# A change to a kernel

A Trainium2 kernel in raw Bass. Each change is traced through the code before it is run; then its result is given, and at the end why.

## The inputs

From the reference program:

~~~python
D_MODEL = 1024
BATCH = 1
SEQ = 512
DEPTH = 2
MEM_LEN = 256
SB_HEADS = 8
SB_HEAD_DIM = 64
SB_WIDTH = SB_HEADS * SB_HEAD_DIM
SB_BLOCK = 128
GDN_HEADS = 4
GDN_HEAD_DIM = 128
GDN_WIDTH = GDN_HEADS * GDN_HEAD_DIM
GDN_CHUNK = 64
CONV_WIDTH = 4
MIX_WIDTH = SB_WIDTH + GDN_WIDTH
OFF_SB = 3 * SB_WIDTH
OFF_GQKV = OFF_SB + 3 * GDN_WIDTH
OFF_GZ = OFF_GQKV + GDN_WIDTH
OFF_GA = OFF_GZ + GDN_HEADS
N_IN = OFF_GA + GDN_HEADS
XATTN_HEADS = 4
XATTN_HEAD_DIM = D_MODEL // XATTN_HEADS
D_FF = 2816
RMS_EPS = 1e-6
L2_EPS = 1e-6
F32 = jnp.float32
HEAD_DIM = 64
D_MIX = D_MODEL
N_HEADS_FOX = D_MIX // (2 * HEAD_DIM)
N_HEADS_DIL = D_MIX // (2 * HEAD_DIM)
D_FOX = N_HEADS_FOX * HEAD_DIM
D_DIL = N_HEADS_DIL * HEAD_DIM
N_IN_2 = 4 * D_FOX + N_HEADS_FOX + 4 * D_DIL
PLE_DIM = 256
ROPE_THETA = 500000.0
ROPE_DIM = HEAD_DIM // 4
DILATED_PATTERNS = ((128, 1), (512, 4), (2048, 16))
BLOCK = 128
EPS = 1e-6
NEG = -1e30
FORGET_BIAS_INIT = 3.0
_drawn_inputs = setup_inputs
def setup_inputs(seed=0):
    out = dict(first_inputs(seed))
    for name, value in second_inputs(seed + 1).items():
        if name != "x":
            out[name + "_2"] = value
    return out
def setup_inputs(seed=0):
    import zlib
    import numpy as np
    out = dict(_drawn_inputs(seed))
    spreads = {}
    factors = {'ffn1_norm': 4.939,
     'sb_out_norm': 4.295,
     'gdn_out_norm': 6.884,
     'xattn_norm': 8.0,
     'mem_norm': 8.0,
     'ffn2_norm': 7.545,
     'final_norm': 3.119,
     'norm_g_2': 3.229,
     'b_f_2': 47.808,
     'qk_norm_g_2': 5.925,
     'ple_norm_g_2': 12.395}
    for name, (base, spread) in spreads.items():
        noise = np.random.default_rng([zlib.crc32(name.encode()), seed]).standard_normal(out[name].shape)
        drawn = base * np.exp(spread * noise) if base else spread * noise
        out[name] = jnp.asarray(drawn.astype(out[name].dtype))
    for name, factor in factors.items():
        out[name] = (out[name] * factor).astype(out[name].dtype)
    return out
~~~

## The kernel

This version passes the check below. Parts that the changes do not touch are left out, as marked.

~~~python
import numpy as np
import concourse.bass as bass
from concourse import mybir
F32 = mybir.dt.float32
F32R = mybir.dt.float32r
I32 = mybir.dt.int32
ALU = mybir.AluOpType
ACT = mybir.ActivationFunctionType
AX = mybir.AxisListType
P = 128
D = 1024
S = 512
# ... lines 13 to 16 left out
F = 2816
# ... lines 18 to 23 left out
GD_HEADS, GD_DIM = 4, 128
XA_HEADS, XA_DIM = 4, 256
HEADS2, DIM2 = 8, 64
ROPE_DIM, ROPE_THETA = 16, 500000.0
LEVELS = 7
HALF = P // 2
# ... lines 30 to 40 left out
    at, off = {}, 0
    for name, n in parts:
        at[name] = (off, n)
# ... lines 44 to 54 left out
def constants():
    c = np.zeros((P, N_CON), np.float32)
    def put(name, a):
        at, n = CON[name]
        c[:, at:at + n] = a
    r = np.arange(P)
    row, col = r[:, None], r[None, :]
# ... lines 62 to 70 left out
        at = CON["levels"][0] + n * HALF
        c[:, at:at + HALF] = (i // (2 * b) == j // (2 * b)) & (i // b % 2 == 1) & (j // b % 2 == 0)
    at = CON["levels"][0] + (LEVELS - 1) * HALF
    c[:, at:at + HALF] = i == j
    half = ROPE_DIM // 2
# ... lines 76 to 92 left out
        at = CON["dilated"][0] + (TB - 1 - n) * P
# ... lines 94 to 97 left out
class Signal:
    def __init__(self, k, name, count):
        self.sem, self.base = k.semaphore(name), k.claim(name, count)
    def at(self, n):
        return self.sem, self.base + n
# ... lines 103 to 116 left out
    runs = []
# ... lines 118 to 123 left out
class Kernel:
    RAWS, HIGHS, BANKS = 3, 2, 4
    PARTS = (4, 2)
    def __init__(self, nc, slabs):
# ... lines 128 to 131 left out
        keep = self.keep
# ... lines 133 to 155 left out
        self.ps = nc.alloc_psum_tensor("banks", [P, 8, S], F32)
# ... lines 157 to 161 left out
        self.bank_free = nc.alloc_semaphore("bank_free")
# ... lines 163 to 165 left out
        self.sums = nc.alloc_semaphore("sums_added")
# ... lines 167 to 198 left out
    def at(self, name, shape, offset, dt=F32):
        return self.nc.alloc_sbuf_tensor_at(name, shape, dt, offset=offset)
    def scratch(self, name, shape, offset, dt=F32):
        return self.at(name, shape, self.region + offset, dt)
    def keep(self, name, shape, dt=F32):
        t = self.at(name, shape, self.top, dt)
        self.top += -(-int(np.prod(shape[1:])) * 4 // 32) * 32
        return t
    def claim(self, what, n=1):
        at = self.counts.get(what, 0)
# ... lines 209 to 211 left out
        at, size = CON[name]
# ... lines 213 to 237 left out
    def load(self, sp, g):
        if g < len(self.order):
# ... lines 240 to 242 left out
            to, of = self.raw[:, g % self.RAWS, 0:w], self.slabs[at][:, 0:w]
            if half:
                to = to.rearrange("p (s w) -> p s w", s=2)
                of = self.slabs[at:at + 2, :, half[0] * w // 2:(half[0] + 1) * w // 2].rearrange("s p w -> p s w")
# ... lines 247 to 255 left out
    def low(self, dve, g):
        if g < len(self.order):
            w = self.order[g][1]
            dve.wait_ge(self.hi_ready, g + 1)
            self.nc.vector.tensor_tensor(self.wl[:, g % self.RAWS, 0:w], self.raw[:, g % self.RAWS, 0:w],
                                         self.wh[:, g % self.HIGHS, 0:w].bitcast(F32), ALU.subtract) \
                .then_inc(self.split_done, 1)
# ... lines 263 to 266 left out
        ins = self.nc.vector.tensor_tensor(self.wl[:, g % self.RAWS, t], self.raw[:, g % self.RAWS, t],
                                           self.wh[:, g % self.HIGHS, t].bitcast(F32), ALU.subtract)
        if half:
            ins.then_inc(self.split_done, 1)
    def weights(self, g):
        return lambda at, n=P: (self.wh[:, g % self.HIGHS, at:at + n], self.wl[:, g % self.RAWS, at:at + n])
# ... lines 273 to 312 left out
class NextX:
# ... lines 314 to 335 left out
    def low(self, dve, c):
        k = self.k
        dve.wait_ge(k.xh_ready, self.x0 + c + 1)
        k.nc.vector.scalar_tensor_tensor(out=self.x[1][:, c, :], in0=k.h[:, c, :], scalar=self.gain[:, c:c + 1],
                                         in1=self.x[0][:, c, :].bitcast(F32), op0=ALU.mult, op1=ALU.subtract) \
            .then_inc(k.x_ready, 1)
# ... lines 342 to 353 left out
    def __init__(self, k, x, columns=False):
        self.k, self.x, self.columns = k, x, columns
# ... lines 356 to 361 left out
        mm = nc.tensor.matmul(k.ps[:, 7, :], k.ones[:], k.sumsq[:], start=True, stop=True)
# ... lines 363 to 476 left out
    def __init__(self, slabs, at, width, moving, evac, kind="pair", extra=None, before=None):
        self.slabs, self.at, self.width, self.moving, self.evac = slabs, at, width, moving, evac
        self.kind, self.extra, self.before = kind, extra, before
class Job:
    def __init__(self, n, sem, value):
        self.n, self.bank, self.sem, self.value = n, n % Kernel.BANKS, sem, value
class Project(Stage):
    def __init__(self, k, runs, x=None, norm=None, sides=(), first=False):
# ... lines 485 to 490 left out
        self.jobs = []
# ... lines 492 to 506 left out
        for jobs in self.jobs[s:]:
# ... lines 508 to 572 left out
    def pair(self, pe, r, s, fresh, early):
        k, w = self.k, self.k.weights(self.g0 + s)
        xh, xl, cols = r.moving
# ... lines 576 to 595 left out
    def tokens(self, pe, r, s):
        k, w = self.k, self.k.weights(self.g0 + s)
        xh, xl, cols = r.moving
        blocks = cols // P
        for tb in range(blocks):
# ... lines 601 to 608 left out
    def wide(self, pe, r, s, i):
        k = self.k
        xh, xl, cols = r.moving
        jobs, second = self.jobs[s + 1 - i % 2], i % 2
        for tb, job in enumerate(jobs):
# ... lines 614 to 627 left out
        job, half = self.jobs[s + 1 - i % 2][0], FC // 2
# ... lines 629 to 636 left out
    def gate(self, pe, r, s, fresh, i):
# ... lines 638 to 640 left out
        jobs = self.jobs[s]
# ... lines 642 to 645 left out
        def gate(out):
# ... lines 647 to 668 left out
class CopyOut(Evacuation):
    def __init__(self, dest, rows, cols=S, scale=None, then=None):
        self.dest, self.rows, self.cols, self.scale, self.then = dest, rows, cols, scale, then
# ... lines 672 to 676 left out
    def vector(self, k, dve, jobs, n, i):
        to, of = self.dest[:, 2 * i + n, 0:self.cols], k.ps[:, jobs[n].bank, 0:self.cols]
# ... lines 679 to 684 left out
class TokensOut(Evacuation):
    def __init__(self, dest, columns):
        self.dest, self.columns = dest, columns
    def vector(self, k, dve, jobs, n, i):
        of = k.ps[:, jobs[n].bank, :].rearrange("p (t c) -> p t c", c=2 * P)
        to = self.dest[:, 2 * n:2 * n + 2, i * 2 * P:(i + 1) * 2 * P]
        r = self.columns[:, 2 * n:2 * n + 2].unsqueeze(2).broadcast_to([P, 2, 2 * P])
        ins = k.nc.vector.tensor_tensor(to, of, r, ALU.mult)
# ... lines 693 to 695 left out
        self.dest, self.columns = dest, columns
    def vector(self, k, dve, jobs, n, i):
        to = self.dest[:, n, i // 2 * S:(i // 2 + 1) * S]
# ... lines 699 to 721 left out
        to = (self.silu, self.hid)[n][:, i % 2, :]
# ... lines 723 to 744 left out
        self.next_x, self.gate, self.product = next_x, gate, product
# ... lines 746 to 792 left out
class LoadX(Stage):
# ... lines 794 to 797 left out
    def sync(self, sp):
        k, (xT, fin, con, par1, par2) = self.k, self.sources
        rows = xT.rearrange("(c p) s -> c p s", p=P)
# ... lines 801 to 861 left out
class Store(Stage):
    def __init__(self, k, out, gated):
        self.k, self.out, self.jobs, self.last = k, out, [jobs[1] for jobs in gated.jobs], gated.jobs[-1]
    def sync(self, sp):
        k, rows = self.k, self.out.rearrange("(c p) s -> c p s", p=P)
# ... lines 867 to 869 left out
        for half in range(2):
            t = slice(half * S // 2, (half + 1) * S // 2)
            sp.wait_ge(k.bank_free, self.last[half].n + 1)
            sp.dma_start(rows[KC - 1][:, t], k.h[:, KC - 1, t]).then_inc(k.stored, 16)
        sp.wait_ge(k.stored, 16 * (KC + 1))
def par1(k, l, name):
    at, n = PAR1[name]
    return k.par1[:, l, at:at + n]
def par2(k, l, name):
    at, n = PAR2[name]
    return k.par2[:, l, at:at + n]
class HeadNorm(Side):
    PAIRS, BUFFERS = 4, 3
    def __init__(self, k, jobs, sq, tables, at):
        self.k, self.jobs, self.sq, self.tables = k, jobs, sq, tables
# ... lines 885 to 910 left out
    def low(self, p):
        return self.sq_lo[p % self.BUFFERS][:]
    def turns(self, p):
        return sum(1 for q in range(p + 1) if self.jobs[q // self.PAIRS][3] is not None)
    def scalar(self, act, s):
        nc, ps = self.k.nc, self.k.ps
        for p, t, a, job in self.turned(s, 3):
# ... lines 918 to 920 left out
            nc.scalar.activation(self.turn_hi[:], a, ACT.Copy).then_inc(self.turn_hi_ready.sem, 1)
        for p, a, job, is_q in self.due(s, 1):
            act.wait_ge(self.k.bank_free, self.of.jobs_before(s))
# ... lines 924 to 929 left out
            nc.scalar.activation(self.sq_hi[:], self.buf(p), ACT.Copy).then_inc(self.hi_ready.sem, 1)
# ... lines 931 to 938 left out
        nc, ps = self.k.nc, self.k.ps
# ... lines 940 to 972 left out
        nc, ps = self.k.nc, self.k.ps
# ... lines 974 to 991 left out
class TokenProducts(Side):
# ... lines 993 to 995 left out
        self.both = k.scratch("token_w", [P, KC, P], offset, F32R)
        self.rows = k.scratch("token_rows", [P, S], offset + 8192)
# ... lines 998 to 1002 left out
        self.rows_ready = Signal(k, "tokenproducts_rows_ready", 1)
        self.turned_ready = Signal(k, "tokenproducts_turned_ready", 1)
        self.copied = Signal(k, "tokenproducts_copied", 1)
    def gpsimd(self, pool):
        pool.wait_ge(self.k.slab_used, self.of.g0)
        self.k.nc.gpsimd.memset(self.both[:].bitcast(F32), 0.0).then_inc(self.zeroed.sem, 1)
    def scalar(self, act, s):
        if s == 0:
            act.wait_ge(*self.zeroed.at(1))
            self.k.nc.scalar.activation(self.both[:, :, 0:8], self.w, ACT.Copy).then_inc(self.hi_ready.sem, 1)
    def vector(self, dve, s):
# ... lines 1014 to 1018 left out
        elif s == 2:
            dve.wait_ge(*self.ready.at(1))
            nc.vector.tensor_tensor(self.rows[:], self.k.ps[:, 6, :], self.k.rstd[:], ALU.mult) \
              .then_inc(self.rows_ready.sem, 1)
# ... lines 1023 to 1025 left out
    def tensor(self, pe, s):
# ... lines 1027 to 1035 left out
        elif s == 4:
            pe.wait_ge(*self.rows_ready.at(1))
# ... lines 1038 to 1041 left out
class ForgetGates(Side):
# ... lines 1043 to 1050 left out
        self.rows_ready = Signal(k, "forgetgates_rows_ready", 1)
# ... lines 1052 to 1059 left out
    def vector(self, dve, s):
# ... lines 1061 to 1070 left out
        elif s == 6:
# ... lines 1072 to 1075 left out
            nc.vector.tensor_copy(copies, a.unsqueeze(2).broadcast_to([P, TB, 3, H])).then_inc(self.soft_ready.sem, 1)
        elif s == 7:
            chain = Chain(dve, self.chained, 4)
            sums = k.ps[:, 6, :]
            dve.wait_ge(*self.rows_ready.at(1))
            to = self.key_sum[:, P:P + S]
            chain(nc.vector.tensor_copy(to, sums))
            for at in (32, 96):
                low = slice(at, at + 32)
                chain(nc.vector.tensor_tensor(to[low], sums[low], to[low].bitcast(F32), ALU.subtract))
            nc.vector.tensor_copy(self.key_sum[:, 0:P], self.key_sum[:, P:2 * P])
    def tensor(self, pe, s):
        if s == 7:
# ... lines 1089 to 1093 left out
            mm.then_inc(self.rows_ready.sem, 1)
class SplitInput(Side):
    def __init__(self, k, src, hi, lo, buf, after):
        self.k, self.src, self.hi, self.lo, self.buf, self.after = k, src, hi, lo, buf, after
# ... lines 1098 to 1102 left out
    def scalar(self, act, s):
        if s == 1:
            act.wait_ge(*self.landed.at(16))
            self.k.nc.scalar.activation(self.hi[:], self.buf[:], ACT.Copy).then_inc(self.hi_ready.sem, 1)
# ... lines 1107 to 1114 left out
UNITS = TB * GD_HEADS
# ... lines 1116 to 1132 left out
        self.sums = Signal(k, "gate_sums", 1)
# ... lines 1134 to 1139 left out
class Mixer(Stage):
# ... lines 1141 to 1145 left out
        at = hbm(STREAM1, l * SLABS1, "gdn")
# ... lines 1147 to 1185 left out
        self.z_ready, self.clamped, self.exp_done = signal("sb_z", pairs), signal("sb_clamped", H), signal("sb_exp", H)
# ... lines 1187 to 1200 left out
        self.kb_ready, self.turned, self.kept = signal("gd_kb", TB), signal("gd_turned", TB), signal("gd_kept", TB)
# ... lines 1202 to 1219 left out
    def of(self, a, c):
# ... lines 1221 to 1239 left out
    def gpsimd(self, pool):
# ... lines 1241 to 1271 left out
        for g in range(2):
            for r in range(2):
                rows, units = self.rows(r), self.group(g)
# ... lines 1275 to 1289 left out
    def rows(self, r):
        return slice(HALF * r, HALF * r + HALF)
# ... lines 1292 to 1302 left out
    def tensor(self, pe):
        k, nc, ps = self.k, self.k.nc, self.k.ps
# ... lines 1305 to 1331 left out
        def values(p):
# ... lines 1333 to 1338 left out
            for b in range(TB):
                n = S - b * P
                for c in range(2):
                    at = KEY_AT[c][b]
                    mm = nc.tensor.matmul(ps[64 * c:64 * c + 64, 2, b * P:S],
                                          v[:, b, (2 * p + c) * SB_DIM:(2 * p + c + 1) * SB_DIM],
                                          self.prob[:, at:at + n], start=b == 0, stop=b == TB - 1,
                                          skip_group_check=True)
# ... lines 1347 to 1368 left out
        for b in (2, 3):
            pe.wait_ge(k.bank_free, self.banks_ready[b])
# ... lines 1371 to 1375 left out
        pe.wait_ge(k.bank_free, self.banks_ready[0])
        v_block(2)
        v_block(3).then_inc(k.slab_used, 1)
        for p in range(self.PAIRS):
            slab_ready(2 * p)
            if p == 0:
                pe.wait_ge(k.bank_free, self.banks_ready[1])
                slab(0, 8, 16)
                pe.wait_ge(k.bank_free, self.v_ready[1])
# ... lines 1385 to 1417 left out
    def tensor_rows(self, pe, c):
# ... lines 1419 to 1432 left out
        if c >= 2:
            pe.wait_ge(*self.kept.at(c - 1))
# ... lines 1435 to 1450 left out
            nc.tensor.transpose(self.bank(grow)[:, h, :], self.heads(4, c)[:, h, :], k.c("ident"))
        pe.wait_ge(*self.kb_ready.at(c + 1))
        for h in range(GD_HEADS):
            mm = nc.tensor.transpose(self.bank(brow)[:, h, :], self.heads(8, c)[:, h, :], k.c("ident"))
# ... lines 1455 to 1461 left out
    def tensor_product(self, pe, n, g):
        nc = self.k.nc
        if n == 0:
            pe.wait_ge(*(self.kept, self.vb_kept)[g].at(3))
# ... lines 1466 to 1469 left out
        units = range(8 * g, 8 * g + 8)
        for u in units:
            for r in range(2):
                rows = self.rows(r)
# ... lines 1474 to 1476 left out
    def tensor_change(self, pe, n, g):
# ... lines 1478 to 1481 left out
        for u in range(8 * g, 8 * g + 8):
            for r in range(2):
                rows = self.rows(r)
                mm = nc.tensor.matmul(self.change_bank(g)[rows, u - 8 * g, :], self.m1[rows, u, :],
                                      self.odd(self.dh[rows, u:u + 1, :], n), start=True, stop=True,
                                      skip_group_check=True)
# ... lines 1488 to 1572 left out
    def scalar(self, act):
        k, nc, g = self.k, self.k.nc, self.gates
        soft, raw, sc = self.soft, self.raw, self.scores()
        def exps(p):
            for c in range(2):
                act.wait_ge(*self.clamped.at(2 * p + c + 1))
                nc.scalar.activation(self.head(soft, c), self.head(soft, c), ACT.Exp).then_inc(self.exp_done.sem, 1)
        def logs(p):
            for c in range(2):
                act.wait_ge(*self.exp_done.at(2 * p + c + 1))
# ... lines 1583 to 1608 left out
        for to, of in ((self.tail, "neg_tail"), (self.full, "neg_ones")):
            nc.scalar.activation(to[:], k.c(of), ACT.Copy).then_inc(self.signs.sem, 1)
# ... lines 1611 to 1613 left out
        for p in range(self.PAIRS):
# ... lines 1615 to 1631 left out
            if p == 0:
                act.wait_ge(*g.sums.at(1))
                act.wait_ge(*g.kend_sum.at(1))
                nc.scalar.activation(g.bg[:], k.ps[:, 2, 0:UNITS], ACT.Exp).then_inc(g.exps.sem, 1)
                nc.scalar.activation(g.egl[:], k.ps[:, 2, UNITS:2 * UNITS], ACT.Exp).then_inc(g.exps.sem, 1)
# ... lines 1637 to 1680 left out
        for c in range(TB):
            act.wait_ge(*self.w_ready.at(c + 1))
            nc.scalar.activation(self.of(self.kbg, c), self.bank(c), ACT.Copy).then_inc(self.w_copied.sem, 1)
# ... lines 1684 to 1688 left out
    def scalar_rows(self, act, c):
# ... lines 1690 to 1692 left out
        nc.scalar.activation(self.of(self.egrow, c), self.bank(grow), ACT.Exp).then_inc(self.egrow_done.sem, 1)
    def scalar_decay(self, act, c):
        nc = self.k.nc
        act.wait_ge(*self.diff_done.at(c + 1))
        nc.scalar.activation(self.of(self.dec, c), self.of(self.dec, c), ACT.Exp).then_inc(self.dec_exp.sem, 1)
    def scalar_keep(self, act, c, part):
# ... lines 1699 to 1702 left out
        to, col = (self.kend, g.kend) if part else (self.kbg, g.bg)
# ... lines 1704 to 1706 left out
        if part:
            ins.then_inc(self.kept.sem, 1)
# ... lines 1709 to 1716 left out
    def vector(self, dve):
        k, nc, g = self.k, self.k.nc, self.gates
        soft, raw, ps, sc = self.soft, self.raw, self.k.ps, self.scores()
# ... lines 1720 to 1742 left out
        def v_out(n):
# ... lines 1744 to 1747 left out
            of = ps[:, 2 - 2 * n, :].rearrange("p (t c) -> p t c", c=2 * P)
            r = k.rcol[:, 2 * n:2 * n + 2].unsqueeze(2).broadcast_to([P, 2, 2 * P])
            nc.vector.tensor_tensor(self.v[:, 2 * n:2 * n + 2, 2 * P:4 * P], of, r, ALU.mult).then_inc(k.bank_free, 1)
# ... lines 1751 to 1792 left out
        for p in range(self.PAIRS):
# ... lines 1794 to 1811 left out
            if p == 0:
                dve.wait_ge(*g.sums.at(1))
                nc.vector.tensor_copy(g.gsum[:], ps[:, 2, 0:UNITS]).then_inc(g.gc_kept.sem, 1)
# ... lines 1815 to 1872 left out
        ins = self.k.nc.vector.scalar_tensor_tensor(out=self.mem_lo[:, c, :], in0=self.mem[:, c, :],
                                                    scalar=self.mem_gain[:, c:c + 1],
                                                    in1=self.mem_hi[:, c, :].bitcast(F32),
                                                    op0=ALU.mult, op1=ALU.subtract)
# ... lines 1877 to 1898 left out
    def vector_lower(self, dve, c):
        nc, kk = self.k.nc, self.base(c)[2]
        lt, dec, low = self.of(self.lt, c), self.of(self.dec, c), slice(HALF, P)
# ... lines 1902 to 1917 left out
    def vector_unit(self, dve, c):
        ident, dh = self.mask(LEVELS - 1).unsqueeze(1).broadcast_to([P, GD_HEADS, HALF]), self.of(self.dh, c)
        dve.wait_ge(*self.dt_chain.at(c + 1))
        self.k.nc.vector.tensor_tensor(dh, ident, dh, ALU.subtract).then_inc(self.dt_ready.sem, 1)
    def vector_turn(self, dve, c):
        dve.wait_ge(*self.dt_ready.at(c + 1))
        self.k.nc.vector.transpose(self.of(self.d, c), self.of(self.dh, c)).then_inc(self.d_ready.sem, 1)
# ... lines 1925 to 1945 left out
    def vector_scan(self, dve):
        nc, H, g = self.k.nc, GD_HEADS, self.gates
        for c in range(TB):
            dve.wait_ge(*self.u_ready.at(c + 1))
            nc.vector.tensor_copy(self.of(self.vb, c), self.bank(4 + c)).then_inc(self.u_copied.sem, 1)
            self.memory_low(dve, KC // 2 + c)
        for c in range(TB):
            dve.wait_ge(*self.u_copied.at(c + 1))
            if c == 0:
                nc.vector.tensor_copy(self.vn[:, 0, :, :], self.of(self.vb, 0)).then_inc(self.vn_ready.sem, 1)
# ... lines 1956 to 1981 left out
class GdnNorm(Side):
# ... lines 1983 to 1992 left out
    def scalar(self, act, s):
# ... lines 1994 to 2016 left out
        elif s == 5:
            for c in range(4):
                act.wait_ge(*self.gated.at(c + 1))
                nc.scalar.activation(self.x[0][:, 4 + c, :], self.y[:, c, :], ACT.Copy).then_inc(self.hi_ready.sem, 1)
        elif s == 4:
            act.wait_ge(*self.mixer.normed.at(12))
            for c in range(4):
                nc.scalar.activation(self.x[0][:, c, :], self.mixer.o[:, c, :], ACT.Copy).then_inc(self.mixer.hi_ready.sem, 1)
# ... lines 2025 to 2067 left out
class MemoryStats(Side):
# ... lines 2069 to 2078 left out
    def scalar(self, act, s):
# ... lines 2080 to 2083 left out
        elif s == 4:
            act.wait_ge(*self.total.at(1))
            for n, (to, of) in enumerate(((k.mrow, k.ps[:, 6, 0:M]), (k.mcol, k.ps[:, 6, M:M + M // P]))):
                nc.scalar.activation(to[:], of, ACT.Ln, scale=1.0 / D, bias=EPS).then_inc(self.logged.sem, 1)
# ... lines 2088 to 2106 left out
class CrossAttend(Stage):
    TURNED = 6
    def __init__(self, k, slabs, x, queries, to, at, q, kt, v):
        self.k, self.x, self.queries, self.to, self.q, self.kt, self.v = k, x, queries, to, q, kt, v
# ... lines 2111 to 2113 left out
        self.jobs = [[Job(k.claim("job"), k.half_done, k.claim("half") + 1),
                      Job(k.claim("job"), k.slab_used, self.g0 + s + 1)] for s in range(2)]
        (a, b), (c, d) = ([job.bank for job in jobs] for jobs in self.jobs)
        self.units, B = XA_HEADS * TB, TB
# ... lines 2118 to 2121 left out
        self.mx, self.nm, self.sm, self.ri = (
            k.scratch(n, [P, B], at + 12288 + 32 * i)
            for i, n in enumerate(("row_max", "minus_row_max", "row_sum", "row_scale")))
        self.z_ready, self.max_ready, self.neg_ready = (Signal(k, f"attend_{n}", 16) for n in ("z", "max", "neg"))
        self.exp_done, self.inv_ready, self.p_ready = (Signal(k, f"attend_{n}", 16) for n in ("exp", "inv", "p"))
# ... lines 2127 to 2129 left out
        self.y_ready, self.hi_ready, self.lo_ready = (Signal(k, f"attend_{n}", 8) for n in ("y", "hi", "lo"))
# ... lines 2131 to 2136 left out
    def weights(self, u):
        return self.prob[:, u % TB, :]
    def col(self, a, u):
        return a[:, u % TB:u % TB + 1]
# ... lines 2141 to 2143 left out
    def tensor(self, pe):
        k, nc, ps = self.k, self.k.nc, self.k.ps
        xh, xl, _ = self.x
        def scores(h):
            pe.wait_ge(k.bank_free, self.queries_of(h))
            for u in range(TB * h, TB * h + TB):
                if u >= TB:
                    pe.wait_ge(*self.exp_done.at(u - 3))
                if h == 1 and u % TB == 2:
                    pe.wait_ge(k.bank_free, self.queries_of(2))
# ... lines 2154 to 2158 left out
        def slab(s):
            pe.wait_ge(k.split_done, self.g0 + s + 1)
            w = k.weights(self.g0 + s)
            for c, job in enumerate(self.jobs[s]):
                pe.wait_ge(k.bank_free, job.n - k.BANKS + 1)
# ... lines 2164 to 2167 left out
        def turn(h):
            if h == 0:
                pe.wait_ge(*self.exp_done.at(TB))
# ... lines 2171 to 2180 left out
        def out(h):
            pe.wait_ge(*self.pt_first.at(h + 1))
            pe.wait_ge(*self.pt_rest.at(h + 1))
            if h == 0:
                pe.wait_ge(k.bank_free, self.queries_of(3))
            elif h == 1:
                pe.wait_ge(*self.y_ready.at(2))
            elif h == 2:
                pe.wait_ge(*self.exp_done.at(self.units))
            else:
                pe.wait_ge(*self.y_ready.at(4))
# ... lines 2192 to 2211 left out
        pe.wait_ge(*self.y_ready.at(6))
    def scalar(self, act):
        k, nc, ps = self.k, self.k.nc, self.k.ps
        def exp(u):
# ... lines 2216 to 2218 left out
            nc.scalar.activation(self.weights(u), self.scores_of(u), ACT.Exp, bias=self.col(self.nm, u),
                                 accum_out=self.col(self.sm, u)).then_inc(self.exp_done.sem, 1)
        def scale(u):
            act.wait_ge(*self.inv_ready.at(u + 1))
            nc.scalar.activation(self.weights(u), self.weights(u), ACT.Copy, scale=self.col(self.ri, u)) \
# ... lines 2224 to 2230 left out
        def copy_first(h):
# ... lines 2232 to 2234 left out
            nc.scalar.activation(self.pt[:, h % 2, 0, :], ps[:, self.TURNED, :], ACT.Copy) \
              .then_inc(self.pt_first.sem, 1)
        def high(h):
            for c in (2 * h, 2 * h + 1):
                act.wait_ge(*self.y_ready.at(c + 1))
                nc.scalar.activation(self.to[0][:, c, :], k.sq[:, c % 2, :], ACT.Copy).then_inc(self.hi_ready.sem, 1)
# ... lines 2241 to 2254 left out
    def vector(self, dve):
        k, nc, ps = self.k, self.k.nc, self.k.ps
        def top(u):
            dve.wait_ge(*self.z_ready.at(u + 1))
            nc.vector.tensor_reduce(self.col(self.mx, u), self.scores_of(u), AX.X, ALU.max) \
              .then_inc(self.max_ready.sem, 1)
            dve.wait_ge(*self.max_ready.at(u + 1))
            if u >= TB:
                dve.wait_ge(*self.exp_done.at(u - 3))
            nc.vector.tensor_scalar(self.col(self.nm, u), self.col(self.mx, u), -1.0, None, ALU.mult) \
              .then_inc(self.neg_ready.sem, 1)
        def invert(u):
            dve.wait_ge(*self.exp_done.at(u + 1))
            if u >= TB:
                dve.wait_ge(*self.p_ready.at(u - 3))
            nc.vector.reciprocal(self.col(self.ri, u), self.col(self.sm, u)).then_inc(self.inv_ready.sem, 1)
        def soften(h):
            top(TB * h)
            for u in range(TB * h, TB * h + TB):
                if u % TB < TB - 1:
                    top(u + 1)
                invert(u)
        def queries(s):
            for n, job in enumerate(self.jobs[s]):
# ... lines 2279 to 2285 left out
        def take(h):
            dve.wait_ge(*self.o_ready.at(h + 1))
            for c in (2 * h, 2 * h + 1):
                if c >= 2:
                    dve.wait_ge(*self.lo_ready.at(c - 1))
                nc.vector.tensor_copy(k.sq[:, c % 2, :], ps[:, self.out_banks[h][c % 2], :]) \
                  .then_inc(self.y_ready.sem, 1)
        def low(h):
            for c in (2 * h, 2 * h + 1):
                dve.wait_ge(*self.hi_ready.at(c + 1))
                nc.vector.tensor_tensor(self.to[1][:, c, :], k.sq[:, c % 2, :], self.to[0][:, c, :].bitcast(F32),
                                        ALU.subtract).then_inc(self.lo_ready.sem, 1)
# ... lines 2298 to 2301 left out
        k.low(dve, self.g0 + 2)
# ... lines 2303 to 2308 left out
        low(0)
        take(1)
        copy_rest(3)
        low(1)
        take(2)
        low(2)
        k.low(dve, self.g0 + 3)
        take(3)
        low(3)
class AttendPairs(Stage):
    TURNED = 4
    OUT = 6
    UNITS = 3
    BLOCKS = ((0, 1), (2,), (3,))
    WIDTH = (384, 384, 512)
    def __init__(self, k, before, heads, slab, gates, to, at, scores, bias, value, table, gate):
        self.k, self.to, self.scores, self.bias, self.value, self.table, self.gate = k, to, scores, bias, value, table, gate
        self.before, self.heads, self.gates, self.n, self.x = before, heads, gates, len(before.slabs), to
        before.split_later = True
        self.ident = k.c("ident")
        self.banks_ready = k.counts["job"]
        assert k.BANKS == 4 and self.banks_ready % 4 == 2
        k.order.append((slab, SLAB))
        self.g0 = k.claim("slab")
        self.jobs = [Job(k.claim("job"), k.half_done, k.claim("half") + 1),
                     Job(k.claim("job"), k.slab_used, self.g0 + 1)]
        for c, job in enumerate(self.jobs):
# ... lines 2336 to 2349 stand in the diff
        self.part_ready = Signal(k, "attend_o", 24)
        self.y_ready = Signal(k, "attend_y", 8)
        self.hi_ready = Signal(k, "attend_hi", 8)
        self.lo_ready = Signal(k, "attend_lo", 8)
    def input_ready(self, pe, i):
        pe.wait_ge(*self.lo_ready.at(i + 1))
    def bank(self, u, c):
        return self.k.ps[:, 2 - 2 * (u % 2) + c, 0:self.WIDTH[u % self.UNITS]]
    def half(self, u, r):
        return self.k.ps[:, self.TURNED + r, :].rearrange("p (c t) -> p c t", c=2)[:, :, 0:self.WIDTH[u % self.UNITS] // 2]
    def kept(self, u, r):
        return self.pt[:, 2 * (u % 2) + r, :].rearrange("p (c t) -> p c t", c=2)[:, :, 0:self.WIDTH[u % self.UNITS] // 2]
# ... lines 2362 to 2369 stand in the diff
        n = u % self.UNITS
        at = 2 * sum(self.WIDTH[:n]) + c * self.WIDTH[n]
        return self.prob[:, at:at + self.WIDTH[n]]
    def blocks(self, u):
        at = 0
        for tb in self.BLOCKS[u % self.UNITS]:
            yield tb, slice(at, at + (tb + 1) * P)
# ... lines 2377 to 2385 stand in the diff
        def score(u):
            p, n = divmod(u, self.UNITS)
            if u >= 2:
                pe.wait_ge(*self.neg_ready.at(2 * (u - 1)))
            for i, (tb, at) in enumerate(self.blocks(u)):
                for c in range(2):
                    mm = self.scores(self.bank(u, c)[:, at], p, tb, c, i == 0)
# ... lines 2393 to 2400 stand in the diff
            for b in range(self.WIDTH[u % self.UNITS] // P):
                for r in range(2):
                    rows = slice(64 * r, 64 * r + 64)
                    mm = nc.tensor.transpose(self.half(u, r)[:, c, 64 * b:64 * b + 64],
                                             self.weights(u, c)[rows, b * P:(b + 1) * P],
                                             self.ident[rows, rows])
            mm.then_inc(self.turn_done.sem, 1)
        def out(u):
# ... lines 2409 to 2418 stand in the diff
                    for c in range(2):
                        mm = nc.tensor.matmul(k.ps[64 * c:64 * c + 64, self.out_bank(p), tb * P:(tb + 1) * P],
                                              self.value(p, c, b), self.both(u, c, t),
                                              start=tb == 0, stop=b == tb, skip_group_check=True)
            mm.then_inc(self.part_ready.sem, 1)
        def gate(c, a, b):
            w, (xh, xl) = k.weights(self.g0), self.x
# ... lines 2426 to 2432 left out
        pe.wait_ge(k.bank_free, self.banks_ready - 2)
        score(0)
        pe.wait_ge(k.bank_free, self.banks_ready)
        score(1)
        pe.wait_ge(k.split_done, self.g0 + 1)
        pe.wait_ge(*self.heads.parts.at(7))
        gate(0, 0, KC)
        score(2)
        gate(1, 0, KC // 2)
        for u in range(units):
            turn(u, 0)
# ... lines 2444 to 2466 stand in the diff
        pool.wait_ge(*self.hi_ready.at(p + 1))
        self.k.nc.gpsimd.tensor_tensor(xl[:, p, :], self.k.sq[:, p % 2, :], xh[:, p, :].bitcast(F32), ALU.subtract) \
            .then_inc(self.lo_ready.sem, 1)
    def scalar(self, act):
        k, nc = self.k, self.k.nc
        xh, xl = self.to
        y, units, pairs = k.sq, HEADS2 * self.UNITS, HEADS2
        def exp(u):
            for c in range(2):
                act.wait_ge(*self.neg_ready.at(2 * u + c + 1))
# ... lines 2477 to 2490 stand in the diff
            nc.scalar.activation(xh[:, p, :], y[:, p % 2, :], ACT.Copy).then_inc(self.hi_ready.sem, 1)
        for side in self.before.sides:
            side.scalar(act, self.n)
        exp(0)
        exp(1)
# ... lines 2496 to 2498 left out
        for u in range(units):
            if u > 1 and u + 2 < units:
                exp(u + 2)
            keep(u)
            if u == 0:
                self.gates.scalar(k, act, self.jobs, 1, 1)
            elif u == 1:
                exp(3)
            if u % self.UNITS == 1 and u >= self.UNITS:
                high(u // self.UNITS - 1)
        high(pairs - 1)
        k.high(act, self.g0 + 2)
    def vector(self, dve):
        k, nc, ps = self.k, self.k.nc, self.k.ps
        xh, xl = self.to
        y, units, pairs = k.sq, HEADS2 * self.UNITS, HEADS2
        def top(u):
            dve.wait_ge(*self.z_ready.at(u + 1))
            if u >= 3:
                dve.wait_ge(*self.turn_done.at(2 * (u - 2)))
                dve.wait_ge(*self.exp_done.at(2 * (u - 2)))
            for c in range(2):
                for tb, at in self.blocks(u):
                    ins = nc.vector.tensor_tensor_reduce(self.weights(u, c)[:, at], self.bank(u, c)[:, at],
                                                         self.table(u // self.UNITS)[:, S - (tb + 1) * P:S],
# ... lines 2524 to 2539 stand in the diff
                dve.wait_ge(*self.part_ready.at(u - 1))
            nc.vector.tensor_copy(self.kept(u, 0), self.half(u, 0)).then_inc(self.pt_a.sem, 1)
        def take(p):
# ... lines 2543 to 2548 stand in the diff
            dve.wait_ge(self.jobs[n].sem, self.jobs[n].value)
            self.gates.vector(k, dve, self.jobs, n, 1)
        self.heads.by_sine(dve, self.n)
        top(0)
        top(1)
        self.heads.by_cosine(dve, self.n)
        for side in self.before.sides:
# ... lines 2556 to 2577 stand in the diff
        k.low(dve, self.g0 + 2)
class RopeTables(Side):
    MAGIC = 12582912.0
    STEPS = (6.28125, 1.9350051879882812e-03, 3.0199e-07)
    def __init__(self, k, pos, cos, sin, tables, at):
        self.k, self.pos, self.cos, self.sin, self.tables = k, pos, cos, sin, tables
# ... lines 2584 to 2591 left out
    def sync(self, sp):
        sp.wait_ge(self.k.slab_used, self.of.g0)
        sp.dma_start(self.pi[:], self.pos.broadcast_to([P, S])).then_inc(self.landed.sem, 16)
    def vector(self, dve, s):
# ... lines 2596 to 2600 left out
        elif s == 1:
# ... lines 2602 to 2613 left out
        elif s == 2:
            self.tables.make(self.k, dve, Chain(dve, self.chained, self.made))
        elif s == 3:
# ... lines 2617 to 2625 left out
class BiasTables:
    def __init__(self, k, at):
        self.causal = k.scratch("causal_wide", [P, S], at)
        self.dilated = k.c("dilated")
        self.pick = k.at("pick_head", [P, HEADS2], k.first_at, F32R)
        self.heads = k.at("heads64_r", [P, P], k.first_at + 64, F32R)
        self.rope = k.at("rope_r", [P, P], k.first_at + 576, F32R)
    def make(self, k, dve, chain):
# ... lines 2634 to 2636 left out
        for at in (0, 64):
            half = slice(at, at + 64)
            chain(nc.vector.tensor_tensor(self.pick[half], k.c("ident", at, HEADS2)[half],
                                          k.c("ident", at + 32, HEADS2)[half], ALU.add))
# ... lines 2641 to 2654 left out
    def at(self, name):
        return hbm(STREAM1, self.l * SLABS1, name)
# ... lines 2657 to 2672 left out
        at = self.at("sb_qk")
# ... lines 2674 to 2701 left out
class SecondLayer:
    def __init__(self, k, l, pT, cos, sin, tables):
# ... lines 2704 to 2708 left out
        self.gate = k.scratch("gate", [P, 8, S], 49152)
# ... lines 2710 to 2713 left out
    def at(self, name):
        return hbm(STREAM2, DEPTH * SLABS1 + self.l * SLABS2, name)
# ... lines 2716 to 2729 left out
        runs = [run for n, qk, v, g in (("fox", self.fox_qk, self.fox_v, CopyOut(self.gate[:, 0:4, :], k.rstd, then=ACT.Silu)),
                                        ("dil", self.dil_qk, self.dil_v, self.gates)) for run in (
            Run(4, self.at(f"{n}_qk"), SLAB, moving, CopyOut(qk, k.rstd)),
            Run(2, self.at(f"{n}_v"), SLAB, moving, WideOut(v, k.rcol), "wide"),
            Run(2 if n == "fox" else 1, self.at(f"{n}_g"), SLAB, moving, g))]
# ... lines 2735 to 2737 left out
    def mix(self):
        k, H, tables = self.k, HEADS2, self.tables
        def of(p, fox, dil):
# ... lines 2741 to 2806 left out
def ffn_slabs(w_in, w_out):
    gate, up = w_in[:, :F], w_in[:, F:]
# ... lines 2809 to 2875 left out
~~~

## The check

Each version is built for the chip and then run in the instruction-level simulator with its race detector on. The run must end, and the outputs must be finite and agree with the reference within bounds. A version can fail by a data race, a semaphore race, a deadlock, NaN or inf, wrong values, a read of memory that it has not written, or a refusal by the build. The simulator fills memory that was never written with NaN and refuses most reads of bytes that still belong to an earlier tile.

## Change 1, to the kernel above

~~~diff
--- before.py
+++ after.py
@@ -2336,14 +2336,14 @@
             job.bank = self.OUT + c
         self.prob = k.scratch("weights", [P, 2 * sum(self.WIDTH)], at)
         self.pt = k.scratch("weights_turned", [P, 4, S], at + 10240)
-        self.nm, self.sm, self.ri = (
-            k.scratch(n, [P, 8], at + 24576 + 32 * i) for i, n in enumerate(("minus_row_max", "row_sum", "row_scale")))
+        self.nm, self.ri = (k.scratch(n, [P, 8], at + 24576 + 32 * i) for i, n in enumerate(("minus_row_max", "row_scale")))
+        self.sm = k.scratch("row_sum", [P, 2, 8], at + 24640)
         self.z_ready = Signal(k, "attend_z", 24)
         self.neg_ready = Signal(k, "attend_neg", 48)
         self.exp_done = Signal(k, "attend_exp", 48)
-        self.inv_ready = Signal(k, "attend_inv", 24)
-        self.p_a = Signal(k, "attend_p", 24)
-        self.p_b = Signal(k, "attend_max", 24)
+        self.inv_ready = Signal(k, "attend_inv", 8)
+        self.rows_ready = Signal(k, "attend_p", 8)
+        self.gate_scaled = Signal(k, "attend_max", 8)
         self.turn_done = Signal(k, "attend_turned_a", 48)
         self.pt_a = Signal(k, "attend_pt_a", 24)
         self.pt_b = Signal(k, "attend_pt_first", 24)
@@ -2362,8 +2362,8 @@
     def both(self, u, c, t):
         n = 2 * (u % 2)
         return self.pt[:, n:n + 2, c * S // 2 + t:c * S // 2 + t + 64]
-    def by_scalar(self, u):
-        return u % self.UNITS == 1
+    def inverse_rows(self, p):
+        return self.k.ps[:, self.out_bank(p + 1), :].rearrange("p (t r c) -> p t r c", t=4, r=2)
     def out_bank(self, p):
         return self.OUT + p % 2
     def weights(self, u, c):
@@ -2377,9 +2377,6 @@
             at += (tb + 1) * P
     def col(self, a, tb, c):
         return a[:, 2 * tb + c:2 * tb + c + 1]
-    def cols(self, a, u):
-        tbs = self.BLOCKS[u % self.UNITS]
-        return a[:, 2 * tbs[0]:2 * tbs[-1] + 2]
     def tensor(self, pe):
         k, nc = self.k, self.k.nc
         units, pairs = HEADS2 * self.UNITS, HEADS2
@@ -2393,8 +2390,23 @@
             for c in range(2):
                 mm = self.bias(self.bank(u, c), p, n, c) or mm
             mm.then_inc(self.z_ready.sem, 1)
+        def rows(p):
+            pe.wait_ge(*self.inv_ready.at(p + 1))
+            if p:
+                pe.wait_ge(*self.y_ready.at(p))
+            else:
+                pe.wait_ge(k.bank_free, self.jobs[1].n + 1)
+            to = self.inverse_rows(p)
+            for tb in range(4):
+                for r in range(2):
+                    of = slice(64 * r, 64 * r + 64)
+                    for c in range(2):
+                        mm = nc.tensor.matmul(to[64 * c:64 * c + 64, tb, r, :],
+                                              self.col(self.ri, tb, c)[of].broadcast_to([64, 64]), self.ident[of, of],
+                                              start=True, stop=True, skip_group_check=True)
+            mm.then_inc(self.rows_ready.sem, 1)
         def turn(u, c):
-            pe.wait_ge(*(self.p_a, self.p_b)[c].at(u + 1))
+            pe.wait_ge(*self.exp_done.at(2 * u + c + 1))
             if c == 0 and u >= 1:
                 pe.wait_ge(*self.pt_a.at(u))
                 pe.wait_ge(*self.pt_b.at(u))
@@ -2409,10 +2421,10 @@
             p, n = divmod(u, self.UNITS)
             pe.wait_ge(*self.pt_a.at(u + 1))
             pe.wait_ge(*self.pt_b.at(u + 1))
-            if n == 0 and p >= 2:
-                pe.wait_ge(*self.y_ready.at(p - 1))
+            if n == 0 and p:
+                pe.wait_ge(*self.gate_scaled.at(p))
             elif n == 0:
-                pe.wait_ge(k.bank_free, self.jobs[p].n + 1)
+                pe.wait_ge(k.bank_free, self.jobs[0].n + 1)
             for tb, at in self.blocks(u):
                 for b in range(tb + 1):
                     t = at.start // 2 + 64 * b
@@ -2444,23 +2456,18 @@
             turn(u, 1)
             if u == 0:
                 gate(1, KC // 2, KC)
+            p, n = divmod(u, self.UNITS)
             if u + 3 < units:
                 score(u + 3)
             if u >= 1:
                 out(u - 1)
+            if n == 2:
+                rows(p)
         out(units - 1)
     def sync(self, sp):
         self.k.load(sp, self.g0 + 3)
     def gpsimd(self, pool):
-        for u in range(HEADS2 * self.UNITS):
-            pool.wait_ge(*self.inv_ready.at(u + 1))
-            for tb, at in self.blocks(u):
-                w = self.weights(u, 1)[:, at]
-                ins = self.k.nc.gpsimd.tensor_scalar(w, w, self.col(self.ri, tb, 1), None, ALU.mult)
-            ins.then_inc(self.p_b.sem, 1)
-            if u % self.UNITS == 1 and 2 * self.UNITS <= u < (HEADS2 - 1) * self.UNITS:
-                self.low(pool, u // self.UNITS - 2)
-        for p in range(HEADS2 - 3, HEADS2):
+        for p in range(HEADS2):
             self.low(pool, p)
     def low(self, pool, p):
         xh, xl = self.to
@@ -2477,14 +2484,12 @@
                 for tb, at in self.blocks(u):
                     w = self.weights(u, c)[:, at]
                     ins = nc.scalar.activation(w, w, ACT.Exp, scale=-1.0, bias=self.col(self.nm, tb, c),
-                                               accum_out=self.col(self.sm, tb, c))
+                                               accum_out=self.col(self.sm[:, u // self.UNITS % 2, :], tb, c))
                 ins.then_inc(self.exp_done.sem, 1)
         def keep(u):
             act.wait_ge(*self.turn_done.at(2 * u + 2))
             if u >= 2:
                 act.wait_ge(*self.part_ready.at(u - 1))
-            if self.by_scalar(u):
-                nc.scalar.activation(self.kept(u, 0), self.half(u, 0), ACT.Copy).then_inc(self.pt_a.sem, 1)
             nc.scalar.activation(self.kept(u, 1), self.half(u, 1), ACT.Copy).then_inc(self.pt_b.sem, 1)
         def high(p):
             act.wait_ge(*self.y_ready.at(p + 1))
@@ -2524,16 +2529,13 @@
                                                          -1.0, 3e38, ALU.add, ALU.min,
                                                          accum_out=self.col(self.nm, tb, c))
                 ins.then_inc(self.neg_ready.sem, 1)
-        def invert(u):
-            dve.wait_ge(*self.exp_done.at(2 * u + 2))
-            if u >= 3:
-                dve.wait_ge(*self.p_b.at(u - 2))
-            nc.vector.reciprocal(self.cols(self.ri, u), self.cols(self.sm, u)).then_inc(self.inv_ready.sem, 1)
-            dve.wait_ge(*self.inv_ready.at(u + 1))
-            for tb, at in self.blocks(u):
-                w = self.weights(u, 0)[:, at]
-                ins = nc.vector.tensor_scalar(w, w, self.col(self.ri, tb, 0), None, ALU.mult)
-            ins.then_inc(self.p_a.sem, 1)
+        def invert(p):
+            dve.wait_ge(*self.exp_done.at(2 * (self.UNITS * p + 3)))
+            nc.vector.reciprocal(self.ri[:], self.sm[:, p % 2, :]).then_inc(self.inv_ready.sem, 1)
+        def scale_gate(p):
+            dve.wait_ge(*self.rows_ready.at(p + 1))
+            nc.vector.tensor_tensor(self.gate[:, p, :], self.gate[:, p, :], ps[:, self.out_bank(p + 1), :], ALU.mult) \
+              .then_inc(self.gate_scaled.sem, 1)
         def keep(u):
             dve.wait_ge(*self.turn_done.at(2 * u + 2))
             if u >= 2:
@@ -2543,6 +2545,7 @@
             dve.wait_ge(*self.part_ready.at(self.UNITS * (p + 1)))
             if p >= 2:
                 dve.wait_ge(*self.lo_ready.at(p - 1))
+            dve.wait_ge(*self.gate_scaled.at(p + 1))
             nc.vector.tensor_tensor(y[:, p % 2, :], ps[:, self.out_bank(p), :], self.gate[:, p, :], ALU.mult) \
               .then_inc(self.y_ready.sem, 1)
         def gate(n):
@@ -2556,22 +2559,21 @@
             if side is not self.heads:
                 side.vector(dve, self.n)
         dve.wait_ge(*self.heads.all_done())
-        invert(0)
         gate(0)
         top(2)
-        invert(1)
         k.low_half(dve, self.g0 + 1, 0)
         for u in range(units):
             p, n = divmod(u, self.UNITS)
-            if not self.by_scalar(u):
-                keep(u)
+            keep(u)
             if u == 0:
                 k.low_half(dve, self.g0 + 1, 1)
                 gate(1)
             if u + 3 < units:
                 top(u + 3)
-            if u + 2 < units:
-                invert(u + 2)
+            if n == 1:
+                invert(p)
+            elif n == 2:
+                scale_gate(p)
             if n == 0 and p >= 1:
                 take(p - 1)
         take(pairs - 1)
~~~

### Trace

1. Hunks, all in `AttendPairs`.
- Init: `sm` becomes [P,2,8] at `at + 24640`; `ri` moves to `at + 24608`; `inv_ready` count 8; `p_a`, `p_b` replaced by `rows_ready`, `gate_scaled` (8 each).
- `by_scalar` replaced by `inverse_rows(p)`: PSUM bank `out_bank(p + 1)` viewed [P,4,2,64].
- `cols` removed.
- New PE `rows(p)`: 16 matmuls into that bank; `turn` waits on `exp_done` instead of `p_a`/`p_b`.
- `out`: wait at n == 0 becomes `gate_scaled.at(p)`, or `jobs[0]` for p = 0.
- PE loop calls `rows(p)` at n == 2; Pool loses its scaling, keeps `low(p)` for p = 0..7.
- `exp` accumulates into `sm[:, p % 2, :]`; ScalarE `keep` loses the `kept(u, 0)` copy.
- DVE: `invert(p)` per pair, new `scale_gate(p)`.
- `take` waits on `gate_scaled.at(p + 1)`.
- DVE loop: `keep(u)` for every u, `invert` at n == 1, `scale_gate` at n == 2.

2. Space. Before: nm 24576, sm 24608, ri 24640, end 24672. After: nm 24576..24608, ri 24608..24640, sm 64 bytes to 24704. There is no overlap among them; growth is 32 bytes. What lies at `at + 24672` is in lines left out.

3. Counts. `inv_ready`, `rows_ready` and `gate_scaled` each rise once per pair, p = 0..7, so 8. `pt_a` now comes from DVE `keep` for all 24 units. The claims agree.

4. Is `sm` complete and protected? `invert(p)` waits `exp_done.at(2 * (3p + 3))`, which covers units 3p..3p+2: blocks (0,1), (2,), (3,) times c = 0,1 fill columns 0..7 of half p % 2. Pair p+2 rewrites that half at `exp(3p+6)`, which waits `neg_ready` from `top(3p+6)`, issued in DVE trip 3p+3, after `invert(p)` in trip 3p+1. `top(3p+5)` and `scale_gate(p)` sit between; `scale_gate(p)` waits `rows_ready.at(p + 1)`, which follows `inv_ready.at(p + 1)`. The reciprocal has therefore completed, by semaphores.

5. Is `ri` overwritten while `rows(p)` reads it? `invert(p+1)` in trip 3p+4 follows `scale_gate(p)` in trip 3p+2 and its wait on `rows_ready.at(p + 1)`. That wait closes it.

6. Deadlock, p = 0. ScalarE issues `exp(0)`, `exp(1)`, lines 2496 to 2498 (left out; the loop gives no `exp(2)`, so it stands before the loop), then `keep(0)`. DVE trip 1: `keep(1)`, `top(4)` (needs `turn_done.at(4)`, `exp_done.at(4)`, and `score(4)` from PE trip 1), `invert(0)` needs `exp_done.at(6)`. PE trip 2: `turn(2)`, `score(5)` needs `neg_ready.at(8)` from `top(3)`, `out(1)`, `rows(0)` needs `inv_ready.at(1)`. DVE trip 2: `keep(2)` needs `turn_done.at(6)`, given before `rows(0)`; `top(5)`; `scale_gate(0)`. PE trip 4: `out(3)` needs `gate_scaled.at(1)`, given. Middle: `rows(1)` in trip 5 needs `y_ready.at(1)` from `take(0)` in DVE trip 3, which needs `part_ready.at(3)` from `out(2)` in PE trip 3. Last: `rows(7)` in trip 23 needs `take(6)` from trip 21; `take(7)` needs `out(23)`, issued after the loop. Pool `low(p)` follows `high(p)`, which follows `take(p)`; `take(p+2)` waits `lo_ready.at(p + 1)`. No cycle appears.

7. Bank ownership across engines. `rows(0)` writes bank 7 after `bank_free >= jobs[1].n + 1`. `rows(1)` writes bank 6 after `take(0)` has read it. `out(3)` writes bank 7 after `scale_gate(0)` has read it. `take(p)` reads `gate[:, p, :]` after its own wait on `gate_scaled`. Whether the gate values for p = 4..7 are final before `scale_gate` depends on `self.gates.vector` and `self.gates.scalar`, which are left out; for p = 0 the gate comes from the earlier projection.

8. Removed waits. `turn` reached `exp` through `p_a`/`p_b`; it now waits `exp_done.at(2u + c + 1)` directly. `top(u)` keeps `turn_done.at(2 * (u - 2))` and `exp_done.at(2 * (u - 2))`, which guard `weights` and `nm` of unit u-3. DVE `keep` holds the same two waits that the ScalarE copy had. Banks 4 and 5 are still read by separate engines.

9. Values of `rows`. `matmul(out, lhsT, rhs)` gives out[m, j] = sum over k of ri[64r+k, 2tb+c] times ident[64r+k, 64r+j] = ri[64r+j, 2tb+c]. Column index in the bank is tb·128 + r·64 + j, partition half c is the head. In `out`, `both(u, c, t)` has shape [P,2,64] with the r index first, so its columns tb·128 + r·64 + j are the same queries, on partitions 64c onward. Layouts match. Each matmul has `start=True, stop=True` and overwrites, so clearing written-bits harms nothing. Then `out` at tb == 0 restarts the bank as before. Unnormalised weights are at most 1, sums at least 1; no overflow arises.

10. Neighbours on TensorE inside `rows`. The operands are `ri[of]` and `ident[of, of]` with `of = slice(64 * r, 64 * r + 64)`. The Trainium skill, page "TensorE: Matmul & The Clock Gate", states that the row of the tile position is the start partition of the operands, the column is the start partition of the output, and matmuls in distinct row groups run concurrently. Running the loop for p = 0, tb = 0, all in bank 7:
- r=0, c=0: row tile 0, partitions 0..63, columns 0..63.
- r=0, c=1: row tile 0, partitions 64..127, columns 0..63.
- r=1, c=0: row tile 64, partitions 0..63, columns 64..127.
- r=1, c=1: row tile 64, partitions 64..127, columns 64..127.
- tb=1, r=0, c=0: row tile 0 again, partitions 0..63.

Is anything placed between the row-0 and row-64 writes to bank 7, partitions 0..63? Only one matmul on the other partition half; no wait exists in the loop, and the sole increment is on the last `mm`.

11. Does queue order suffice? The Trainium skill, page "PSUM — Partial Sum Buffer", states that different column tiles may share a bank at once, that different row tiles may not, that software must synchronise them, and that two such writes into one bank and quadrant were measured to raise the collision error with outputs of four or more fp32 columns. These outputs are 64 columns wide. In-order start and completion does not keep concurrent tiles from overlapping. The existing `turn` also uses row halves but sends r = 0 to bank 4 and r = 1 to bank 5 through `TURNED + r`; the printed `tensor_change` sends each row half to its own output partitions. Of these three, `rows` alone puts both row tiles on the same bank and quadrants.

12. Stationary operand. `broadcast_to([64, 64])` gives a zero column step in fp32, read from SBUF on partitions from dim 0. The Trainium skill does not say that such a step is refused; a build refusal is possible but rests on no printed line.

13. Weighing. Semaphore chains, counts and values close in steps 3 to 9. The row-tile conflict of steps 10 and 11 is present in every schedule, first in `rows(0)` at PE trip 2 of the first `AttendPairs`. A refusal over the zero step would come earlier but is only possible. The forecast is a PSUM bank conflict between the r = 0 and r = 1 matmuls in bank 7.

Verdict before the run: it fails with a data race (chance of passing: 17 in 100).

### Result

The version failed with a data race.

~~~text
PsumBankConflict: PSUM bank conflict (core 0): PE WRITE(banks) and the earlier PE WRITE(banks) both use PSUM bank 7, partitions 0-31, and nothing orders them: the earlier instruction is PE instruction #12310 and engine PE is only synchronized with PE instructions through #12277. PSUM collision: two Tensor Engine matmuls from different row tiles (stationary operands at SBUF partitions 0 and 64, tiling mode 64x64) write the same PSUM bank quadrant (partitions 0-63 and 0-63) without ordering. The PE array runs different row tiles of one tiling mode concurrently; on trn2 this is NRT error 1004 (PSUM_COLLISION) at 4 or more fp32 columns per matmul and silently wrong sums at 1-2 columns.
Prior Instruction I-22170 :  PE Matmult wait:S[bank_free]>=336 out=[dt.float32@banks_set+3584:[[4096, 64], [1, 64]]] in=[dt.float32@constants_59_set:[[2825, 64], [1, 64]], dt.float32@row_scale_254_set:[[8, 64], [0, 64]]] start_tensor_calc=True stop_tensor_calc=True tile_size=(64, 64) tile_position=(0, 0) 
Current Instruction I-22172 :  PE Matmult out=[dt.float32@banks_set+3648:[[4096, 64], [1, 64]]] in=[dt.float32@constants_59_set+180864:[[2825, 64], [1, 64]], dt.float32@row_scale_254_set+512:[[8, 64], [0, 64]]] start_tensor_calc=True stop_tensor_calc=True tile_size=(64, 64) tile_position=(64, 0) 
~~~

## Trying a fix

Steps 10 and 11 found it: I-22170 and I-22172 are the r = 0 and r = 1 matmuls of `rows(0)` at tb = 0, c = 0, bank 7. One 128-row contraction per (tb, c) writes the same 128 columns without a second row tile, so no added wait is needed.

~~~diff
--- before.py
+++ after.py
@@ -2364,5 +2364,5 @@
         return self.pt[:, n:n + 2, c * S // 2 + t:c * S // 2 + t + 64]
     def inverse_rows(self, p):
-        return self.k.ps[:, self.out_bank(p + 1), :].rearrange("p (t r c) -> p t r c", t=4, r=2)
+        return self.k.ps[:, self.out_bank(p + 1), :]
     def out_bank(self, p):
         return self.OUT + p % 2
@@ -2399,10 +2399,8 @@
             to = self.inverse_rows(p)
             for tb in range(4):
-                for r in range(2):
-                    of = slice(64 * r, 64 * r + 64)
-                    for c in range(2):
-                        mm = nc.tensor.matmul(to[64 * c:64 * c + 64, tb, r, :],
-                                              self.col(self.ri, tb, c)[of].broadcast_to([64, 64]), self.ident[of, of],
-                                              start=True, stop=True, skip_group_check=True)
+                for c in range(2):
+                    mm = nc.tensor.matmul(to[64 * c:64 * c + 64, tb * P:(tb + 1) * P],
+                                          self.col(self.ri, tb, c).broadcast_to([P, 64]), self.ident,
+                                          start=True, stop=True, skip_group_check=True)
             mm.then_inc(self.rows_ready.sem, 1)
         def turn(u, c):
~~~

Each product gives `ri[j, 2tb+c]` at column tb·128 + j, the value the two halves gave. All stationary operands now start at partition 0; the two values of c differ only in column tile, as in `out`. Semaphore counts, space and bank waits stay as they were. The remaining risk is a fault the conflict hid: likely a left-out use of the gate, or the 32 bytes past `at + 24672`. Neither shows in printed lines, so a pass is expected. Chance of passing: 82 in 100.

The patched version passed the check.

The run confirms that the semaphore chains, counts and values hold in the simulator; the patched version was not run on a chip. The patch cures the fault, as `rows` no longer has a second row tile, and adds no order. It gives up only the view and the `r` loop, keeping the change. The forecast's left-out gate use was a guess, and it met no fault. Both hunks were tested together, neither alone.

## Why change 1 failed

The deciding rule is in the Trainium skill, page "PSUM — Partial Sum Buffer": different row tiles may not write one bank and quadrant at the same time, even at disjoint columns. Before the change `rows` did not exist, and VectorE and GpSimd scaled the weights in SBUF. `turn` keeps its row halves apart by bank, `self.TURNED + r`. By that page a chip would be harmed: error 1004 (not run).

The trace in hindsight. Steps 10 and 11 decided it, and they hold.

The result bears on step 12: the build accepted the zero step, printed as `[[8, 64], [0, 64]]`; its behaviour on a chip is not run. Step 2 (bytes from `at + 24672`), step 6 (`exp(2)` before the loop) and step 7 (gates for p = 4..7) rested on left-out lines; the patched version keeps that code and met no fault there in the simulator. "`rows` alone" in step 11 can be tested only on printed matmuls. In step 8 the word "still" is wrong for units with `u % 3 == 1`: before the change ScalarE copied both banks 4 and 5 there, and only now does VectorE read bank 4 in every unit. This did not affect the verdict.

To carry over. When new matmuls slice their operands at different start partitions, list row tile, bank and output partitions for each. Two row tiles of one tiling mode on one bank and quadrant need a wait or an explicit drain, separate banks, separate output quadrants or a single row tile; disjoint columns and queue order do not protect them.
